# A change to a kernel

A Trainium2 kernel in Tile. Each change is traced through the code before it is run; then its result is given, and at the end why.

## The inputs

From the reference program:

~~~python
D_MODEL = 2048
BATCH = 1
SEQ = 256
DEPTH = 1
EPS = 1e-6
SSD_WIDTH = D_MODEL // 2
SSD_HEAD_DIM = 64
SSD_HEADS = SSD_WIDTH // SSD_HEAD_DIM
SSD_GROUPS = 2
SSD_STATE = 128
SSD_CONV = 4
SSD_CHUNK = 128
ATT_WIDTH = D_MODEL - SSD_WIDTH
ATT_HEAD_DIM = 128
ATT_HEADS = ATT_WIDTH // ATT_HEAD_DIM
ATT_KV_HEADS = 4
IDX_HEADS = 16
IDX_HEAD_DIM = 64
IDX_TOPK_MAX = 256
Q_BLOCK = 128
D_FF = 4 * D_MODEL
MIX_WIDTH = SSD_WIDTH + ATT_WIDTH
DT_COL_SCALE = 0.1
N_Z = SSD_WIDTH
N_BC = SSD_GROUPS * SSD_STATE
CONV_CH = SSD_WIDTH + 2 * N_BC
N_DT = SSD_HEADS
N_Q = ATT_HEADS * ATT_HEAD_DIM
N_KV = ATT_KV_HEADS * ATT_HEAD_DIM
N_QI = IDX_HEADS * IDX_HEAD_DIM
N_KI = IDX_HEAD_DIM
N_WI = IDX_HEADS
IN_SIZES = (N_Z, CONV_CH, N_DT, N_Q, N_KV, N_KV, N_QI, N_KI, N_WI)
IN_WIDTH = N_Z + CONV_CH + N_DT + N_Q + 2 * N_KV + N_QI + N_KI + N_WI
NSA_HEADS = 8
NSA_KV_GROUPS = 2
NSA_HPG = NSA_HEADS // NSA_KV_GROUPS
NSA_HEAD_DIM = 128
NSA_WIDTH = NSA_HEADS * NSA_HEAD_DIM
def setup_inputs(seed=0):
    out = dict(first_inputs(seed))
    for name, value in second_inputs(seed + 1).items():
        if name != "x":
            out[name + "_2"] = value
    return out
def setup_inputs(seed=0):
    import zlib
    import numpy as np
    out = dict(_drawn_inputs(seed))
    spreads = {}
    factors = {'conv_b': 6.872,
     'g_ssd': 4.369,
     'g_q': 8.0,
     'g_k': 8.0,
     'g_kidx': 4.367,
     'g_mlp': 3.142,
     'ln1_w_2': 8.0,
     'cmp_pe_k_2': 114.632,
     'cmp_pe_v_2': 145.752,
     'cmp_w1_k_2': 2.863,
     'cmp_w2_k_2': 3.009,
     'gdn_norm_w_2': 23.385,
     'ln2_w_2': 17.614,
     'ln_f_w_2': 21.956,
     'rel_table_2': 20.045}
    for name, (base, spread) in spreads.items():
        noise = np.random.default_rng([zlib.crc32(name.encode()), seed]).standard_normal(out[name].shape)
        drawn = base * np.exp(spread * noise) if base else spread * noise
        out[name] = jnp.asarray(drawn.astype(out[name].dtype))
    for name, factor in factors.items():
        out[name] = (out[name] * factor).astype(out[name].dtype)
    return out
~~~

## The kernel

This version passes the check below. Parts that the changes do not touch are left out, as marked.

~~~python
import math
from contextlib import ExitStack
import numpy as np
import concourse.bass as bass
import concourse.tile as tile
from concourse import mybir
F32 = mybir.dt.float32
F32R = mybir.dt.float32r
BF16 = mybir.dt.bfloat16
AF = mybir.ActivationFunctionType
OP = mybir.AluOpType
AX = mybir.AxisListType
BIG = 1e30
SENT = -3e38
EPS = 1e-6
def shape_constants():
    p = np.arange(128)[:, None]
    j = np.arange(128)[None, :]
    same = (p // 64) == (j // 64)
    parts = {
        "ident": p == j,
        "utri": p <= j,
# ... lines 23 to 42 left out
    cols, off, at = [], 0, {}
    for k, a in parts.items():
        a = a.astype(np.float32)
        at[k] = (off, a.shape[1])
# ... lines 47 to 49 left out
def build(ctx, tc, I, out, tap=None, upto=99):
    nc = tc.nc
    V, S, G, PE = nc.vector, nc.scalar, nc.gpsimd, nc.tensor
    tap = tap or (lambda *a: None)
    _, at = shape_constants()
    cst = ctx.enter_context(tc.tile_pool(name="cst", bufs=1))
    stp = ctx.enter_context(tc.tile_pool(name="stp", bufs=3))
    whp = ctx.enter_context(tc.tile_pool(name="whp", bufs=4))
    wlp = ctx.enter_context(tc.tile_pool(name="wlp", bufs=4))
    sb = ctx.enter_context(tc.tile_pool(name="sb", bufs=1))
    sm = ctx.enter_context(tc.tile_pool(name="sm", bufs=2))
    pp = ctx.enter_context(tc.tile_pool(name="pp", bufs=2, space=bass.MemoryType.PSUM))
    drp = ctx.enter_context(tc.tile_pool(name="drp", bufs=1, space=bass.MemoryType.DRAM))
    NP, N4, N2, N1 = 7, 17, 16, 5
    def sp(shape, dt=F32, name="sp"):
        return sb.tile(shape, dt, name=name, tag="sp", bufs=NP)
    def s4(shape, dt=F32, name="s4"):
        return sb.tile(shape, dt, name=name, tag="s4", bufs=N4)
    def s2(shape, dt=F32, name="s2"):
        return sb.tile(shape, dt, name=name, tag="s2", bufs=N2)
    def s1(shape, dt=F32, name="s1"):
        return sb.tile(shape, dt, name=name, tag="s1", bufs=N1)
    def tiny(shape, name, bufs=2):
        return sm.tile(shape, F32, name=name, bufs=bufs)
    def psum(kind, shape):
        return pp.tile(shape, F32, name=kind, bufs=2)
    def tok(a):
        return a.rearrange("(t p) d -> p t d", p=128)
    def x_panels():
        return [sp([128, 2, 512], name=f"X{p}") for p in range(4)]
    x_dram = tok(I["x"][0])
    def rows_in(name, parts, eng=nc.scalar):
        t = s2([128, 128], name=name)
        r = 0
        for ap, n in parts:
            eng.dma_start(t[r:r + n, :], ap)
            r += n
        return t
    def vec(name, n):
        a = I[name]
        a = a[0] if len(a.shape) == 2 else a
        return a.rearrange("(k p) -> k p", p=128), n
    def load_x(p):
        x = sp([128, 2, 512], name=f"X{p}")
        nc.sync.dma_start(x, x_dram[:, :, p * 512:(p + 1) * 512])
        return x
    X = [load_x(0)]
    g_in = rows_in("P0", [vec("g_mix", 16)], nc.sync)
    idt = cst.tile([128, 128], F32, name="idt")
    nc.scalar.dma_start(idt, I["consts"][:, :128])
    ident = idt
    C = cst.tile([128, at["hot"][0] - 128], F32, name="C")
    def const(name):
        o, n = at[name]
        return C[:, o - 128:o - 128 + n]
    utri = const("utri")
    ones = cst.tile([128, 128], F32, name="ones")
    V.memset(ones, 1.0)
    mhalf = cst.tile([128, 32], F32, name="mhalf")
    V.memset(mhalf, -0.5)
    warm = cst.tile([128, 1], F32, name="warm")
    S.activation(warm, mhalf[:, :1], AF.Exp)
    def rows(name, parts, r, t=None):
        t = rows_in(name, parts) if t is None else t
        ps = psum("tp", [128, 512])
        PE.transpose(ps[:, :r], t[:r, :], ident[:r, :r])
        o = cst.tile([128, r], F32, name=name + "T")
        V.tensor_copy(o, ps[:, :r])
        return o
    g_mix = rows("P0", None, 16, g_in)
    def b3(ap, n):
        return ap[:, :, None].to_broadcast([ap.shape[0], ap.shape[1], n])
    def mid(ap, n):
        return ap[:, None, :].to_broadcast([ap.shape[0], n, ap.shape[1]])
    def rstd(ss, inv, name, post=None):
        n = ss.shape[1]
        v = tiny([128, n], "rv" + str(n))
        V.tensor_scalar(v, ss, inv, EPS, op0=OP.mult, op1=OP.add)
        r = tiny([128, n], name)
        G.tensor_tensor(r, v, mhalf[:, :n], op=OP.pow)
        if post:
            V.tensor_scalar(r, r, post, None, op0=OP.mult)
        return r
    junk = cst.tile([128, 512], BF16, name="junk")
    def sumsq(dst, src):
        S.activation(junk[:, :src.shape[-1]], src, AF.Square, accum_out=dst)
    def split(ps, hi, lo, gain=None):
        S.activation(hi, ps, AF.Copy, scale=1.0 if gain is None else gain)
        if gain is None:
            V.tensor_tensor(lo, ps, hi.bitcast(F32), op=OP.subtract)
        else:
            V.scalar_tensor_tensor(lo, ps, gain, hi.bitcast(F32), op0=OP.mult, op1=OP.subtract)
    def quarter(name):
        return s4([128, 4, 256], F32R, name + "h"), s4([128, 4, 256], F32R, name + "l")
    def at_k(act):
        return lambda kt: tuple(a[:, kt % 4, :] for a in act[kt // 4])
    def panel(w, r0, KT, c0, n, lhs, order=None, before=None, tail=0):
        ps = [psum(f"mm{t}", [128, 512]) for t in range(2)]
        order = list(order if order is not None else range(KT))
        first, last = order[0], order[-1]
        kc = 4
        late = []
        def mms(t, kt, wa, wb):
            xh, xl = lhs(kt)
            sl = slice(t * 128, t * 128 + 128)
            PE.matmul(ps[t][:, :n], xh[:, sl], wa, start=kt == first, stop=False)
            PE.matmul(ps[t][:, :n], xh[:, sl], wb, start=False, stop=False)
            PE.matmul(ps[t][:, :n], xl[:, sl], wa, start=False, stop=kt == last)
        for i in range(0, len(order), kc):
# ... lines 159 to 161 left out
            s = stp.tile([128, 2048], F32, name="wst")
            nc.sync.dma_start(s[:, :kc * n].rearrange("p (k n) -> p k n", k=kc),
                              w[r0 + k0 * 128:r0 + (k0 + kc) * 128, c0:c0 + n].rearrange("(k p) n -> p k n", p=128))
            for h in range(2):
                a = whp.tile([128, 1024], F32R, name="whi")
                b = wlp.tile([128, 1024], F32R, name="wlo")
# ... lines 168 to 170 left out
                for kk in range(2):
# ... lines 172 to 174 left out
                    if i + 2 * h + kk < len(order) - tail:
                        mms(1, kt, wa, wb)
                    else:
                        late.append((1, kt, wa, wb))
        for m in late:
            mms(*m)
        return ps
    SPAIRS = (2, 4, 6)
    turn = [0]
    def two_forms():
        f = s4([128, 2, 512], name="ff")
        return f[:, 0].rearrange("p (k t c) -> p k t c", k=2, t=2), f[:, 1].rearrange("p (f c) -> p f c", f=4)
    def a_forms(f, forms, j):
        sf = f[1]
        f = f[0]
        V.tensor_tensor(sf[:, 0], f[:, 0, 1], f[:, 1, 1], op=OP.add)
        V.tensor_tensor(sf[:, 2], f[:, 0, 0], f[:, 0, 1], op=OP.subtract)
        V.tensor_tensor(sf[:, 1], sf[:, 0], f[:, 0, 0], op=OP.subtract)
        V.tensor_tensor(sf[:, 3], f[:, 1, 0], sf[:, 1], op=OP.subtract)
        sh, sl = s2([128, 4, 128], F32R, "sfh"), s2([128, 4, 128], F32R, "sfl")
        split(flat(sf), flat(sh), flat(sl))
        forms[j] = sh, sl
    def forms_of(act, pairs):
        forms = {}
        for j in pairs:
            f = two_forms()
            k0 = 2 * (j % 2)
            h, l = (flat(a[:, k0:k0 + 2]).bitcast(F32) for a in act[j // 2])
            V.tensor_tensor(f[0].rearrange("p k t c -> p (k t c)"), h, l, op=OP.add)
            a_forms(f, forms, j)
        return forms
    def wide(w, r0, c0, lhs, forms, order=range(8)):
        ka, kb = (("mm0", "mm1"), ("tp", "sx"))[::1 - 2 * (turn[0] % 2)]
        turn[0] += 1
        B = {}
        for k, names in zip((ka[0], ka[1], kb[0], kb[1]), (("P2", "P3"), ("P4", "E"), ("P1", "P5"), ("P6", "P7"))):
            for b in names:
                B[b] = psum(k, [128, 512])
        ns = len(forms)
        left = {b: 3 * ns + (0 if b in ("P1", "P5", "P6", "P7") else 6 * (8 - ns)) for b in B}
        left["E"] = 6 * (8 - ns)
        total = dict(left)
        def mm(b, x, y):
            PE.matmul(B[b], x, y, start=left[b] == total[b], stop=left[b] == 1)
            left[b] -= 1
        def product(b, xh, xl, wa, wb):
            mm(b, xh, wa)
            mm(b, xh, wb)
            mm(b, xl, wa)
        def parts(src, n=1024):
            a = whp.tile([128, 1024], F32R, name="whi")
            b = wlp.tile([128, 1024], F32R, name="wlo")
            S.activation(a[:, :n], src, AF.Copy)
            V.tensor_tensor(b[:, :n], src, a[:, :n].bitcast(F32), op=OP.subtract)
            return [(a[:, o:o + 512], b[:, o:o + 512]) for o in range(0, n, 512)]
        for j in order:
            s = stp.tile([128, 2048], F32, name="wst")
            nc.sync.dma_start(s.rearrange("p (k n) -> p k n", k=2),
                              w[r0 + j * 256:r0 + j * 256 + 256, c0:c0 + 1024].rearrange("(k p) n -> p k n", p=128))
            if j not in forms:
                for kk in range(2):
                    xh, xl = lhs(2 * j + kk)
                    wl = parts(s[:, kk * 1024:(kk + 1) * 1024])[::-1]
                    for i, l, b in ((0, 1, "P3"), (1, 1, "E"), (0, 0, "P2"), (1, 0, "P4")):
                        h = slice(i * 128, i * 128 + 128)
                        product(b, xh[:, h], xl[:, h], *wl[l])
                continue
            t13 = sp([128, 2, 512], name="t13")
            V.tensor_tensor(t13, s.rearrange("p (k l n) -> p k l n", k=2, l=2)[:, :, 0],
                            s[:, :1024].rearrange("p (l n) -> p l n", l=2)[:, ::-1], op=OP.subtract)
            t24 = sp([128, 2, 512], name="t24")
            V.tensor_tensor(t24[:, 0], s[:, 1024:1536], t13[:, 0], op=OP.subtract)
            V.tensor_tensor(t24[:, 1], s[:, 1536:], t24[:, 0], op=OP.subtract)
            (a1h, a1l), (a2h, a2l) = lhs(2 * j), lhs(2 * j + 1)
            m1, m2 = slice(0, 128), slice(128, 256)
            sh, sl = forms[j]
            def sums(n):
                return sh[:, n - 1], sl[:, n - 1]
            w11, w22 = parts(s[:, 512:1536])
            product("P1", a1h[:, m1], a1l[:, m1], *w11)
            product("P3", *sums(4), *w22)
            u1, u3 = parts(flat(t13))
            product("P5", *sums(1), *u1)
            product("P7", *sums(3), *u3)
            u2, u4 = parts(flat(t24))
            product("P6", *sums(2), *u2)
            product("P4", a2h[:, m2], a2l[:, m2], *u4)
            (w21,) = parts(s[:, 1536:], 512)
            product("P2", a2h[:, m1], a2l[:, m1], *w21)
        return B, ka
    def shared(B):
        p1, u2, u4, v = (s2([128, 512], name=n) for n in ("cp1", "cu2", "cu4", "cv"))
        S.activation(p1, B["P1"], AF.Copy)
        V.tensor_tensor(u2, B["P6"], p1, op=OP.add)
        V.tensor_tensor(u4, B["P5"], u2, op=OP.add)
        V.tensor_tensor(u2, B["P7"], u2, op=OP.add)
        V.tensor_tensor(v, B["P5"], u2, op=OP.add)
        return ((0, 1, u4, B["P3"]), (1, 1, v, B["E"]), (0, 0, p1, B["P2"]), (1, 0, u2, B["P4"]))
    def store_cols(ps, c0, n, r, segs):
        for lo, hi, dst in segs:
            a, b = max(lo, c0), min(hi, c0 + n)
            if a < b:
                for t in range(2):
                    S.activation(dst(t)[:, a - lo:b - lo], ps[t][:, a - c0:b - c0], AF.Copy, scale=r[:, t:t + 1])
    def both(tile_):
        return lambda t: tile_[:, t]
    def cols(start, total, parts):
        base = total // parts // 2 * 2
        sizes = [base] * parts
        left = total - base * parts
        i = 0
        while left > 0:
            step = min(2, left)
            sizes[i] += step
            left -= step
            i += 1
        o = []
        for z in sizes:
            o.append((start, z))
            start += z
        return o
    def x_to_act(x, q, gain, forms=None, p=0):
        for k0 in range(0, 4, 2):
            ps = psum("tp", [128, 512]).rearrange("p (k t c) -> p k t c", k=2, t=2)
            for kk in range(2):
                for t in range(2):
                    PE.transpose(ps[:, kk, t, :], x[:, t, (k0 + kk) * 128:(k0 + kk + 1) * 128], ident)
            if forms is not None and 2 * p + k0 // 2 in SPAIRS:
                f = two_forms()
                for kk in range(2):
                    S.activation(f[0][:, kk], ps[:, kk], AF.Copy, scale=gain[:, k0 + kk:k0 + kk + 1])
                f_to_act(f, q, k0, forms, 2 * p + k0 // 2)
                continue
            for kk in range(2):
                k = k0 + kk
                split(ps[:, kk].rearrange("p t c -> p (t c)"), q[0][:, k], q[1][:, k], gain[:, k:k + 1])
    def f_to_act(f, q, k0, forms, j):
        fv = f[0].rearrange("p k t c -> p (k t c)")
        split(fv, flat(q[0][:, k0:k0 + 2]), flat(q[1][:, k0:k0 + 2]))
        a_forms(f, forms, j)
    def x_rstd(ssx, name):
        ss = tiny([128, 2], "ssr")
        V.tensor_reduce(ss, ssx, axis=AX.X, op=OP.add)
        return rstd(ss, 1.0 / 2048, name)
    def flat(ap):
        return ap.rearrange("p k c -> p (k c)")
    def add_blocks(B, P):
        out_ = shared(B)
        for i, l, part, bank in out_:
            x = X[2 * P + 1 - l][:, i]
            V.tensor_tensor(x, part, x, op=OP.add)
        for i, l, part, bank in out_:
            x = X[2 * P + 1 - l][:, i]
            V.tensor_tensor(x, bank, x, op=OP.add)
    def ffn(act, forms, w_up, w_down, r, after, tail=0):
        for s_ in range(4):
            hT, hforms = [], {}
            for P in range(2):
                B, tags = wide(w_up, 0, s_ * 2048 + P * 1024, at_k(act), forms)
                us = {}
                for i, l, part, bank in shared(B):
                    V.tensor_tensor(part, bank, part, op=OP.add)
                    S.activation(part, part, AF.Relu, scale=r[:, i:i + 1])
                    S.activation(part, part, AF.Square)
                    us[i, l] = part
                for l in (1, 0):
                    q = quarter("hT")
                    p = len(hT)
                    hT.append(q)
                    for k0 in range(0, 4, 2):
                        pt = psum(tags[k0 // 2], [128, 512])
                        pv = pt.rearrange("p (k t c) -> p k t c", k=2, t=2)
                        for kk in range(2):
                            for t in range(2):
                                c = (k0 + kk) * 128
                                PE.transpose(pv[:, kk, t, :], us[t, l][:, c:c + 128], ident)
                        j = 2 * p + k0 // 2
                        if j in SPAIRS:
                            f = two_forms()
                            S.activation(f[0].rearrange("p k t c -> p (k t c)"), pt, AF.Copy)
                            f_to_act(f, q, k0, hforms, j)
                        else:
                            split(pt, flat(q[0][:, k0:k0 + 2]), flat(q[1][:, k0:k0 + 2]))
            for P in range(2):
                if (s_, P) == (3, 1):
                    for p in (2, 3):
                        ps = panel(w_down, s_ * 2048, 16, p * 512, 512, at_k(hT), tail=tail if p == 3 else 0)
                        for t in range(2):
                            V.tensor_tensor(X[p][:, t], ps[t], X[p][:, t], op=OP.add)
                            after(p, t)
                    continue
                B, _ = wide(w_down, s_ * 2048, P * 1024, at_k(hT), hforms)
                add_blocks(B, P)
                if s_ == 3:
                    for p in range(2):
                        for t in range(2):
                            after(p, t)
    ssx = tiny([128, 2, 4], "ssx", bufs=2)
    xn = []
    def next_x(p):
        if p > 0:
            X.append(load_x(p))
        q = quarter("xn")
        x_to_act(X[p], q, g_mix[:, 4 * p:4 * p + 4])
        xn.append(q)
        for t in range(2):
            sumsq(ssx[:, t, p:p + 1], X[p][:, t])
    w_in = I["w_in"][0]
    QI = [sp([128, 1024], name=f"QI{t}") for t in range(2)]
    KW = tiny([128, 2, 80], "KW", bufs=1)
    r = None
    for c0, n in cols(4624, 1104, 3):
        ps = panel(w_in, 0, 16, c0, n, at_k(xn), before=next_x if r is None else None)
# ... lines 388 to 391 left out
    P1 = rows("P1", [vec("g_mlp", 16), vec("ln1_w_2", 16), vec("ln2_w_2", 16),
                     vec("g_ssd", 8), vec("conv_b", 12), vec("g_q", 1), vec("g_k", 1),
                     vec("gdn_norm_w_2", 1), (I["cmp_pe_k_2"][0], 32)], 103)
    g_mlp, g_ln1, g_ln2 = (P1[:, 16 * i:16 * i + 16] for i in range(3))
# ... lines 396 to 399 left out
    P2 = rows("P2", [(I["conv_w"][0].rearrange("j (k p) -> (j k) p", p=128), 48),
                     (I["cmp_pe_v_2"][0], 32)], 80)
    conv_w, pe_v = P2[:, 0:48], P2[:, 48:80]
    P3 = rows("P3", [(I["conv_w_2"][0].rearrange("j (k p) -> (j k) p", p=128), 96)], 96)
    g_ki = cst.tile([128, 1], F32, name="g_ki")
# ... lines 405 to 407 left out
    V.tensor_scalar(conv_w, conv_w, 0.5, None, op0=OP.mult)
    V.tensor_scalar(conv_b, conv_b, 0.5, None, op0=OP.mult)
    V.tensor_scalar(P3, P3, 0.5, None, op0=OP.mult)
    V.tensor_scalar(g_q, g_q, 128 ** -0.5, None, op0=OP.mult)
    def bcast_row(name, n, cols):
        t = cst.tile([128, n], F32, name="b_" + name)
        a = I[name]
        nc.scalar.dma_start(t, bass.AP(tensor=a.tensor, offset=a.offset, ap=[[0, 128], [1, n]]))
        return t
# ... lines 417 to 428 left out
    KD = s1([128, 2, 128], name="KD")
# ... lines 430 to 432 left out
    ps = psum("tp", [128, 512])
# ... lines 434 to 441 left out
        ps = psum("tp", [128, 512])
# ... lines 443 to 479 left out
        V.tensor_tensor(sel, sel, cm, op=OP.add)
# ... lines 481 to 485 left out
    DT = tiny([128, 2, 16], "DT", bufs=1)
    for c0, n in cols(2560, 2064, 5):
        ps = panel(w_in, 0, 16, c0, n, at_k(xn))
# ... lines 489 to 491 left out
        def tmp(k):
            return tiny([128, n], f"{name}{k}", bufs=1)
        ax, e, d, s2_, p = tmp(0), tmp(1), tmp(2), tmp(3), tmp(4)
        V.scalar_tensor_tensor(ax, x, -1.0, x, op0=OP.mult, op1=OP.max)
        S.activation(e, ax, AF.Exp, scale=-1.0)
        V.tensor_scalar(d, e, 2.0, None, op0=OP.add)
        V.reciprocal(d, d)
        V.tensor_tensor(e, e, d, op=OP.mult)
        V.tensor_tensor(s2_, e, e, op=OP.mult)
# ... lines 501 to 503 left out
        V.scalar_tensor_tensor(p, p, 1.0, e, op0=OP.add, op1=OP.mult)
        V.tensor_scalar(ax, x, 0.0, None, op0=OP.max)
        V.scalar_tensor_tensor(dst, p, 2.0, ax, op0=OP.mult, op1=OP.add)
    dts = tiny([128, 2, 16], "dts", bufs=1)
    V.tensor_tensor(DT, DT, mid(dt_bias, 2), op=OP.add)
    softplus(dts.rearrange("p t h -> p (t h)"), DT.rearrange("p t h -> p (t h)"), 32, "sp1")
    adt = tiny([128, 2, 16], "adt", bufs=1)
    V.tensor_tensor(adt, dts, mid(neg_a, 2), op=OP.mult)
# ... lines 512 to 514 left out
    ps = psum("sx", [128, 512])
# ... lines 516 to 535 left out
    for src, dst, gain, nh in ((lambda t: K1[:, t], [kT], g_k, 4), (lambda t: Q1[t], qT, g_q, 8)):
        for j in range(0, nh, 2):
# ... lines 538 to 542 left out
            S.activation(flat(dst[j // 4][:, j % 4:j % 4 + 2]), ps, AF.Copy, scale=gain)
    def softmax_rows(P, ps, bias, nh, nk, guard=False, gate=None, scale=None):
        if scale is None:
            V.tensor_tensor(P, ps, bias, op=OP.add)
# ... lines 547 to 550 left out
        V.tensor_reduce(nm, P, axis=AX.X, op=OP.max, negate=True)
# ... lines 552 to 561 left out
        V.tensor_tensor(P, P, b3(su, nk), op=OP.mult)
    yatt = [quarter("yatt") for _ in range(2)]
    for g in range(4):
        Ps = []
        for t in range(2):
# ... lines 567 to 571 left out
            P = s2([128, 512], name=f"P{t}")[:, :2 * nk].rearrange("p (e c) -> p e c", e=2)
# ... lines 573 to 575 left out
        ps = psum("tp", [128, 512])
# ... lines 577 to 582 left out
        ps = psum("tp", [128, 512])
# ... lines 584 to 586 left out
        ps = psum("sx", [128, 512])
# ... lines 588 to 592 left out
        k0 = 2 * (g % 2)
# ... lines 594 to 617 left out
        V.scalar_tensor_tensor(acc, th, 1.0, acc, op0=OP.add, op1=OP.mult)
        return acc
    def to_tokens(src, t):
        ps = psum("tp", [128, 512])
        for c in range(4):
            PE.transpose(ps[:, c * 128:(c + 1) * 128], src[:, c, t * 128:(t + 1) * 128], ident)
        return ps
    def v8(ap):
        return ap.rearrange("p (h d) -> p h d", d=64)
    xsd, xdt = [], []
    BC = None
    for p in range(3):
        ps = panel(w_in, 0, 16, 1024 + 512 * p, 512, at_k(xn))
# ... lines 631 to 642 left out
        else:
            BC = xc
    Y = xsd
    ps = psum("tp", [128, 512])
# ... lines 647 to 650 left out
    for t in range(2):
        for g in range(2):
# ... lines 653 to 656 left out
            MT = []
            for q in range(2):
                ps = psum("sx", [128, 512])
                E = s2([128, 4, 128], name="E")
# ... lines 661 to 675 left out
            if t == 1:
# ... lines 677 to 680 left out
                ST = s2([128, 512], name="ST")
                S.activation(ST, ps, AF.Copy)
                ps = psum("sx", [128, 512])
                PE.matmul(ps, BC[:, 2 + g, 128:256], ST, start=True, stop=True)
                yo = s2([128, 512], name="yo")
                V.tensor_tensor(v8(yo), v8(ps), b3(ea[:, 8 * g:8 * g + 8], 64), op=OP.mult)
                V.tensor_tensor(Yg, Yg, yo, op=OP.add)
    def silu_cols(ps, t, n, rh, dst):
        S.activation(dst, ps[t][:, :n], AF.Tanh, scale=rh[:, t:t + 1])
        V.scalar_tensor_tensor(dst, dst, 1.0, ps[t][:, :n], op0=OP.add, op1=OP.mult)
    yssd = []
    rh = tiny([128, 2], "rh")
    V.tensor_scalar(rh, r, 0.5, None, op0=OP.mult)
    for g in range(2):
        ps = panel(w_in, 0, 16, 512 * g, 512, at_k(xn))
        ssg = tiny([128, 2], "ssg")
        z = sp([128, 2, 512], name="z")
# ... lines 698 to 706 left out
            V.tensor_scalar(Yg, Yg, rg[:, t:t + 1], None, op0=OP.mult)
        yssd.append(quarter("yssd"))
        x_to_act(Y[g], yssd[g], g_ssd[:, 4 * g:4 * g + 4])
    mix = yssd + yatt
    xn = []
    ssx = tiny([128, 2, 4], "ssx", bufs=2)
    def x_done(p, xn, gain, ssx, xforms):
        q = quarter("xn")
        x_to_act(X[p], q, gain[:, 4 * p:4 * p + 4], xforms, p)
        xn.append(q)
        for t in range(2):
            sumsq(ssx[:, t, p:p + 1], X[p][:, t])
    X = x_panels()
    xforms = {}
    for p in range(4):
        nc.scalar.dma_start(X[p], x_dram[:, :, p * 512:(p + 1) * 512])
    for p in range(2):
        ps = panel(I["w_out"][0], 0, 16, p * 512, 512, at_k(mix), order=list(range(8, 16)) + list(range(8)))
        for t in range(2):
            V.tensor_tensor(X[p][:, t], ps[t], X[p][:, t], op=OP.add)
        x_done(p, xn, g_mlp, ssx, xforms)
    add_blocks(wide(I["w_out"][0], 0, 1024, at_k(mix), forms_of(mix, (6, 0, 2)), (4, 5, 6, 7, 0, 1, 2, 3))[0], 1)
    for p in (2, 3):
        x_done(p, xn, g_mlp, ssx, xforms)
    r = x_rstd(ssx, "r2")
    x2 = []
    ssx2 = tiny([128, 2, 4], "ssx", bufs=2)
    xsave = drp.tile([128, 4, 2, 512], F32, name="xsave")
    def after1(p, t):
        sumsq(ssx2[:, t, p:p + 1], X[p][:, t])
        if t == 1:
            q = quarter("x2")
            x_to_act(X[p], q, g_ln1[:, 4 * p:4 * p + 4])
            x2.append(q)
            nc.scalar.dma_start(xsave[:, p], X[p])
    ffn(xn, xforms, I["w_up"][0], I["w_down"][0], r, after1)
    if upto == 2:
        for p in range(4):
            nc.sync.dma_start(tok(out[0])[:, :, p * 512:(p + 1) * 512], X[p])
        return
    xn = x2
    r = x_rstd(ssx2, "r3")
    rh = tiny([128, 2], "rh")
    V.tensor_scalar(rh, r, 0.5, None, op0=OP.mult)
    w_in2 = I["w_in_2"][0]
    Z2 = [sp([128, 1024], name=f"Z2{t}") for t in range(2)]
    AB = tiny([128, 2, 16], "AB", bufs=1)
    zcols = cols(5656, 1040, 3)
    def z_panel(c0, n):
        ps = panel(w_in2, 0, 16, c0, n, at_k(xn))
        nz = min(n, 6680 - c0)
        for t in range(2):
            silu_cols(ps, t, nz, rh, Z2[t][:, c0 - 5656:c0 - 5656 + nz])
        store_cols(ps, c0, n, r, [(6680, 6696, both(AB))])
    z_panel(*zcols[2])
    gl = tiny([128, 2, 8], "gl", bufs=1)
# ... lines 763 to 765 left out
    V.tensor_tensor(gl, gl, mid(neg_a2, 2), op=OP.mult)
    beta = tiny([128, 2, 8], "beta", bufs=1)
    S.activation(beta, AB[:, :, 8:16], AF.Tanh, scale=0.5)
    V.tensor_scalar(beta, beta, 0.5, 0.5, op0=OP.mult, op1=OP.add)
# ... lines 770 to 775 left out
        ps = psum("sx", [128, 512])
# ... lines 777 to 787 left out
    lv = const("lv")
    def hd(ap):
        return ap.rearrange("p (h d) -> p h d", d=128)
    def to_heads(src):
        ps = psum("tp", [128, 512])
        for i in range(4):
            PE.transpose(ps[:, i * 128:(i + 1) * 128], src[:, i], ident)
        return ps
    ob = []
    Os = [None] * 4
    GD = [None, None]
    St = [None, None]
    def gdn_in(gi):
        qkv = [None] * 3
        kr, rks, rqs = [], [], []
        for part in (1, 0, 2):
            c0 = 2584 + part * 1024 + gi * 512
            ps = panel(w_in2, 0, 16, c0, 512, at_k(xn))
            if gi == 0 and part == 1:
                decays()
            ch = part * 8 + gi * 4
            qkv[part] = conv_group(ps, r, lambda j, c: P3[:, j * 24 + ch + c:j * 24 + ch + c + 1], None)
            if part == 2:
                continue
            for t in range(2):
                pt = to_tokens(qkv[part], t)
                sq = s2([128, 4, 128], name="gsq")
                S.activation(flat(sq), pt, AF.Square)
                ss = tiny([128, 4], "sg")
                V.tensor_reduce(ss, sq, axis=AX.X, op=OP.add)
                if part == 1:
                    kr.append(s2([128, 4, 128], name="kr"))
                    S.activation(flat(kr[t]), pt, AF.Copy)
                    rks.append(rstd(ss, 1.0, f"rk{t}"))
                else:
                    rqs.append(rstd(ss, 1.0, f"rq{t}", 128 ** -0.5))
        GD[gi] = qkv, kr, rks, rqs
    def gdn_unit(gi, t):
# ... lines 826 to 828 left out
        rk_, rq_ = rks[t], rqs[t]
        kb = kr[t]
# ... lines 831 to 835 left out
        V.tensor_tensor(kd, kb, b3(re_, 128), op=OP.mult)
        V.tensor_tensor(kb, kb, b3(rb, 128), op=OP.mult)
# ... lines 838 to 841 left out
        ps = psum("sx", [128, 512])
        D = s2([128, 4, 128], name="D")
# ... lines 844 to 849 left out
        qgT = s2([128, 4, 128], name="qgT")
# ... lines 851 to 855 left out
        A = s2([128, 4, 128], name="A")
        W = s2([128, 4, 128], name="W")
# ... lines 858 to 867 left out
        V.tensor_tensor(Tt, mid(ident, 4), Tt, op=OP.subtract)
        T = s2([128, 4, 128], name="T")
        S.activation(flat(T), to_heads(Tt), AF.Copy)
        for l in range(1, 6):
            b = 1 << l
            m = 128 // (2 * b)
            N = s2([128, 4, 128], name="N")
            V.tensor_tensor(N, A, mid(lv[:, l * 128:(l + 1) * 128], 4), op=OP.mult)
            P = s2([128, 4, 128], name="Pl")
            G.memset(P, 0.0)
            def half(ap, o):
                return ap.rearrange("p (m o b) -> p m o b", o=2, b=b)[:, :, o]
            def halves(ap, o):
                return ap.rearrange("p h (m o b) -> p (h m) o b", o=2, b=b)[:, :, o]
            def packed(ps):
                return ps[:, :256].rearrange("p (hm b) -> p hm b", b=b)
# ... lines 884 to 887 left out
            S.activation(halves(P, 0), packed(ps), AF.Copy)
            ps = psum("sx", [128, 512])
            for i in range(4):
                PE.matmul(ps[:, i * 64:(i + 1) * 64].rearrange("p (m b) -> p m b", b=b), P[:, i], half(Tt[:, i], 1),
                          start=True, stop=True)
            V.tensor_tensor(halves(Tt, 1), halves(Tt, 1), packed(ps), op=OP.subtract)
            if l < 5:
                T = s2([128, 4, 128], name="T")
                S.activation(flat(T), to_heads(Tt), AF.Copy)
        u = vb
        ps = psum("sx", [128, 512])
        for i in range(4):
            PE.matmul(ps[:, i * 128:(i + 1) * 128], Tt[:, i], vb[:, i], start=True, stop=True)
        S.activation(flat(u), ps, AF.Copy)
        wT = kbg
        ps = psum("sx", [128, 512])
        for i in range(4):
            PE.matmul(ps[:, i * 128:(i + 1) * 128], kbg[:, i], Tt[:, i], start=True, stop=True)
        S.activation(flat(wT), ps, AF.Copy)
        O = s2([128, 4, 128], name="O")
        for e in range(2):
            R = slice(64 * e, 64 * e + 64)
            n = 2 * t + e
            if n > 0:
                ps = psum("sx", [128, 512])
                for i in range(4):
                    PE.matmul(ps[R, i * 128:(i + 1) * 128], wT[:, i, R], St[gi][:, i], start=True, stop=True)
                V.tensor_tensor(flat(u[R]), flat(u[R]), ps[R], op=OP.subtract)
            ps = psum("sx", [128, 512])
            for i in range(4):
                if n > 0:
                    PE.matmul(ps[R, i * 128:(i + 1) * 128], qgT[:, i, R], St[gi][:, i], start=True, stop=False)
                PE.matmul(ps[R, i * 128:(i + 1) * 128], W[R, i, R], u[R, i], start=n == 0, stop=True)
            if n < 3:
                ps2 = psum("sx", [128, 512])
                for i in range(4):
                    PE.matmul(ps2[:, i * 128:(i + 1) * 128], kd[R, i], u[R, i], start=True, stop=True)
                Sn = s2([128, 4, 128], name="St")
                if n == 0:
                    V.tensor_copy(flat(Sn), ps2)
                else:
                    for i in range(4):
                        V.scalar_tensor_tensor(Sn[:, i], St[gi][:, i], eG[:, n, 4 * gi + i:4 * gi + i + 1],
                                               ps2[:, i * 128:(i + 1) * 128], op0=OP.mult, op1=OP.add)
                St[gi] = Sn
            V.tensor_tensor(O[R], hd(ps[R]), b3(rq_[R], 128), op=OP.mult)
        Os[2 * gi + t] = O
    gdn_in(0)
    gdn_unit(0, 0)
    gdn_in(1)
    gdn_unit(0, 1)
    gdn_unit(1, 0)
    gdn_unit(1, 1)
    for c0, n in zcols[:2]:
        z_panel(c0, n)
    ho, hn = at["hot"]
    no, nn = at["neg"]
# ... lines 945 to 949 left out
    nc.scalar.dma_start(rel, I["rel_table_2"])
    ps = psum("sx", [128, 512])
    PE.matmul(ps[:8, :384], rel, hot[:32], start=True, stop=True)
    fr = s2([128, 384], name="fr")
    V.tensor_tensor(fr[:8], ps[:8, :384], neg[:8], op=OP.add)
    frd = drp.tile([8, 384], F32, name="frd")
# ... lines 956 to 962 left out
    NQ = [sp([128, 1024], name=f"NQ{t}") for t in range(2)]
# ... lines 964 to 966 left out
    GA = tiny([128, 2, 24], "GA", bufs=1)
    def nsa_panel(c0, n, before=None):
        ps = panel(w_in2, 0, 16, c0, n, at_k(xn), before=before)
        store_cols(ps, c0, n, r, [(0, 1024, lambda t: NQ[t]), (1024, 1536, both(KVc)), (1536, 2048, both(KVs)),
                                  (2048, 2560, both(KVw)), (2560, 2584, both(GA))])
# ... lines 972 to 974 left out
    def head_T(dst, src, j0, scale=1.0):
        ps = psum("tp", [128, 512])
        pv = ps.rearrange("p (k t c) -> p k t c", k=2, t=2)
        for kk in range(2):
            for t in range(2):
                PE.transpose(pv[:, kk, t], src(t)[:, (j0 + kk) * 128:(j0 + kk + 1) * 128], ident)
        S.activation(flat(dst), ps, AF.Copy, scale=scale)
# ... lines 982 to 998 left out
    def mlp_up(u, w1):
        ps = psum("mm0", [128, 512])
        def part(i):
            s_ = stp.tile([128, 2048], F32, name="wst")
            nc.sync.dma_start(s_.rearrange("p (k n) -> p k n", k=8),
                              w1[i * 1024:(i + 1) * 1024].rearrange("(k p) n -> p k n", p=128))
            for h in range(2):
                a = whp.tile([128, 1024], F32R, name="whi")
                b = wlp.tile([128, 1024], F32R, name="wlo")
# ... lines 1008 to 1019 left out
        ps = psum("sx", [128, 512])
# ... lines 1021 to 1024 left out
        V.tensor_tensor(y, x, x, op=OP.mult)
        V.tensor_scalar(y, y, 0.044715, 1.0, op0=OP.mult, op1=OP.add)
        V.tensor_tensor(y, y, x, op=OP.mult)
        S.activation(y, y, AF.Tanh, scale=math.sqrt(2 / math.pi))
        V.scalar_tensor_tensor(y, y, 1.0, x, op0=OP.add, op1=OP.mult)
        ps = psum("tp", [128, 512])
# ... lines 1031 to 1035 left out
    def mlp_w2(w2):
        w2s = s1([128, 2, 128], name="w2s")
        nc.scalar.dma_start(w2s, w2.rearrange("(k p) n -> p k n", p=128))
        return w2s
    def mlp_prep():
        fs = []
        for j0, pe in ((0, pe_k), (2, pe_v)):
            cT = s2([128, 2, 256], name="cT")
            head_T(cT, lambda t: KVc[:, t], j0)
            fs.append(mlp_in(cT, pe))
        return fs
# ... lines 1047 to 1055 left out
    def up_next(c):
        next(ups)()
    nsa_panel(*nsa_cols[3])
    S.activation(GA, GA, AF.Tanh, scale=0.5)
    V.tensor_scalar(GA, GA, 0.5, 0.5, op0=OP.mult, op1=OP.add)
    nsa_panel(*nsa_cols[4], before=up_next)
    nsa_panel(*nsa_cols[5], before=up_next)
    for gi in range(2):
        obq = quarter("ob")
        ob.append(obq)
        for t in range(2):
            O = Os[2 * gi + t]
# ... lines 1068 to 1079 left out
    ps = psum("sx", [128, 512])
# ... lines 1081 to 1085 left out
    ps = psum("sx", [128, 512])
# ... lines 1087 to 1103 left out
    for t in range(2):
        nv = 7 + 8 * t
        off = 159 if t == 0 else 31
        P = tiny([128, 8, 15], f"Pc{t}", bufs=1)
        V.memset(P, 0.0)
        ps = psum("sx", [128, 512])
# ... lines 1110 to 1118 left out
        V.tensor_reduce(nm, Pv, axis=AX.X, op=OP.max, negate=True)
        V.tensor_scalar(nm, nm, 1e20, None, op0=OP.min)
        V.tensor_tensor(Pv, Pv, b3(nm, nv), op=OP.add)
        S.activation(Pv, Pv, AF.Exp)
        su = tiny([128, 8], "suc")
        V.tensor_reduce(su, Pv, axis=AX.X, op=OP.add)
# ... lines 1125 to 1127 left out
        V.tensor_tensor(Pv, Pv, b3(su, nv), op=OP.mult)
        Pc.append(P)
    oa = []
    for g in range(2):
        oq = quarter("oa")
        oa.append(oq)
        for e2 in range(0, 4, 2):
            PT = []
            for br, (kT_, KV) in enumerate(((ksT, KVs), (kwT, KVw))):
                Ps = []
                for t in range(2):
# ... lines 1139 to 1143 left out
                    P = s2([128, 512], name=f"NP{t}")[:, :2 * nk].rearrange("p (e c) -> p e c", e=2)
# ... lines 1145 to 1178 left out
    M = []
    for p in range(4):
        ps = panel(w_in2, 0, 16, 8744 + p * 512, 512, at_k(xn))
# ... lines 1182 to 1184 left out
        ps = panel(I["w_pb_2"][0], 0, 8, p * 512, 512, at_k(ob))
# ... lines 1186 to 1189 left out
    forms = forms_of(xn, SPAIRS)
    for P in range(2):
        B, _ = wide(w_in2, 0, 6696 + P * 1024, at_k(xn), forms)
# ... lines 1193 to 1197 left out
        for p in (2 * P, 2 * P + 1):
            ps = panel(I["w_pa_2"][0], 0, 8, p * 512, 512, at_k(oa))
            for t in range(2):
                th = ths[p, t]
                V.scalar_tensor_tensor(th, th, 1.0, ps[t], op0=OP.add, op1=OP.mult)
                V.tensor_tensor(M[p][:, t], M[p][:, t], th, op=OP.add)
            q = quarter("mT")
            for k0 in range(0, 4, 2):
                pt = psum("tp", [128, 512])
                pv = pt.rearrange("p (k t c) -> p k t c", k=2, t=2)
                for kk in range(2):
                    for t in range(2):
                        PE.transpose(pv[:, kk, t], M[p][:, t, (k0 + kk) * 128:(k0 + kk + 1) * 128], ident)
                split(pt, flat(q[0][:, k0:k0 + 2]), flat(q[1][:, k0:k0 + 2]), 0.5)
            M[p] = q
    X = x_panels()
    for p in range(4):
        nc.scalar.dma_start(X[p], xsave[:, p])
    xn = []
    xforms = {}
    ssx = tiny([128, 2, 4], "ssx", bufs=2)
    forms = forms_of(M, SPAIRS)
    for P in range(2):
        add_blocks(wide(I["w_o_2"][0], 0, P * 1024, at_k(M), forms)[0], P)
        for p in (2 * P, 2 * P + 1):
            x_done(p, xn, g_ln2, ssx, xforms)
    r = x_rstd(ssx, "r4")
    tap("x3", X[0])
    ssf = tiny([128, 2, 4], "ssx", bufs=2)
    lnf = I["ln_f_w_2"]
    g_f = []
    def after2(p, t):
        if t == 0:
            g_f.append(s2([128, 512], name="lnf"))
# ... lines 1232 to 1242 left out
        S.activation(X[0][:, t], X[0][:, t], AF.Copy, scale=rf)
        nc.sync.dma_start(o[:, :512], X[0][:, t])
        V.tensor_scalar(X[1][:, t], X[1][:, t], rf, None, op0=OP.mult)
        nc.sync.dma_start(o[:, 512:1024], X[1][:, t])
        S.activation(X[2][:, t], X[2][:, t], AF.Copy, scale=rf)
        nc.sync.dma_start(o[:, 1024:1536], X[2][:, t])
    ffn(xn, xforms, I["w_up_2"][0], I["w_down_2"][0], r, after2, tail=8)
_INS = ["x", "g_mix", "w_in", "conv_w", "conv_b", "dt_bias", "a_log", "d_skip", "g_ssd", "g_q", "g_k", "g_kidx",
        "w_out", "g_mlp", "w_up", "w_down", "rel_table_2", "ln1_w_2", "w_in_2", "cmp_pe_k_2", "cmp_pe_v_2",
        "cmp_w1_k_2", "cmp_w2_k_2", "cmp_w1_v_2", "cmp_w2_v_2", "conv_w_2", "a_log_2", "dt_bias_2",
        "gdn_norm_w_2", "w_pa_2", "w_pb_2", "w_o_2", "ln2_w_2", "w_up_2", "w_down_2", "ln_f_w_2"]
def kernel(**inputs):
    import concourse.bacc as bacc
    from concourse.bass_utils import run_bass_kernel_spmd
    nc = bacc.Bacc("TRN2", target_bir_lowering=False, num_devices=1)
    arrays, aps = {}, {}
    for name in _INS + ["consts"]:
        a = shape_constants()[0] if name == "consts" else np.ascontiguousarray(inputs[name])
        arrays[f"in_{name}_dram"] = a
        aps[name] = nc.dram_tensor(f"in_{name}_dram", a.shape, mybir.dt.from_np(a.dtype), kind="ExternalInput").ap()
    out = nc.dram_tensor("out_0_dram", (1, 256, 2048), F32, kind="ExternalOutput").ap()
# ... lines 1264 to 1268 left out
~~~

## The check

Each version is built for the chip and then run in the instruction-level simulator with its race detector on. The run must end, and the outputs must be finite and agree with the reference within bounds. A version can fail by a data race, a semaphore race, a deadlock, NaN or inf, wrong values, a read of memory that it has not written, or a refusal by the build. The simulator fills memory that was never written with NaN and refuses most reads of bytes that still belong to an earlier tile. Tile gives a tile its slot at its first write; tiles of one tag take their slots in the order in which the code first writes them, while other ready work may be reordered; a deadlock over slots is found when the kernel is built.

## Change 1, to the kernel above

~~~diff
--- before.py
+++ after.py
@@ -203,14 +203,15 @@
             V.tensor_tensor(f[0].rearrange("p k t c -> p (k t c)"), h, l, op=OP.add)
             a_forms(f, forms, j)
         return forms
-    def wide(w, r0, c0, lhs, forms, order=range(8)):
+    def wide(w, r0, c0, lhs, forms, order=range(8), spairs=None, hooks={}):
         ka, kb = (("mm0", "mm1"), ("tp", "sx"))[::1 - 2 * (turn[0] % 2)]
         turn[0] += 1
         B = {}
         for k, names in zip((ka[0], ka[1], kb[0], kb[1]), (("P2", "P3"), ("P4", "E"), ("P1", "P5"), ("P6", "P7"))):
             for b in names:
                 B[b] = psum(k, [128, 512])
-        ns = len(forms)
+        spairs = tuple(forms) if spairs is None else spairs
+        ns = len(spairs)
         left = {b: 3 * ns + (0 if b in ("P1", "P5", "P6", "P7") else 6 * (8 - ns)) for b in B}
         left["E"] = 6 * (8 - ns)
         total = dict(left)
@@ -228,14 +229,16 @@
             V.tensor_tensor(b[:, :n], src, a[:, :n].bitcast(F32), op=OP.subtract)
             return [(a[:, o:o + 512], b[:, o:o + 512]) for o in range(0, n, 512)]
         for j in order:
+            if j in hooks:
+                hooks[j]()
             s = stp.tile([128, 2048], F32, name="wst")
             nc.sync.dma_start(s.rearrange("p (k n) -> p k n", k=2),
                               w[r0 + j * 256:r0 + j * 256 + 256, c0:c0 + 1024].rearrange("(k p) n -> p k n", p=128))
-            if j not in forms:
+            if j not in spairs:
                 for kk in range(2):
                     xh, xl = lhs(2 * j + kk)
                     wl = parts(s[:, kk * 1024:(kk + 1) * 1024])[::-1]
-                    for i, l, b in ((0, 1, "P3"), (1, 1, "E"), (0, 0, "P2"), (1, 0, "P4")):
+                    for i, l, b in ((0, 0, "P2"), (0, 1, "P3"), (1, 0, "P4"), (1, 1, "E")):
                         h = slice(i * 128, i * 128 + 128)
                         product(b, xh[:, h], xl[:, h], *wl[l])
                 continue
@@ -269,7 +272,7 @@
         V.tensor_tensor(u4, B["P5"], u2, op=OP.add)
         V.tensor_tensor(u2, B["P7"], u2, op=OP.add)
         V.tensor_tensor(v, B["P5"], u2, op=OP.add)
-        return ((0, 1, u4, B["P3"]), (1, 1, v, B["E"]), (0, 0, p1, B["P2"]), (1, 0, u2, B["P4"]))
+        return ((0, 0, p1, B["P2"]), (0, 1, u4, B["P3"]), (1, 0, u2, B["P4"]), (1, 1, v, B["E"]))
     def store_cols(ps, c0, n, r, segs):
         for lo, hi, dst in segs:
             a, b = max(lo, c0), min(hi, c0 + n)
@@ -326,11 +329,16 @@
         for i, l, part, bank in out_:
             x = X[2 * P + 1 - l][:, i]
             V.tensor_tensor(x, bank, x, op=OP.add)
-    def ffn(act, forms, w_up, w_down, r, after, tail=0):
+    def ffn(act, forms, w_up, w_down, late, after, tail=0):
+        r = None
+        def hook():
+            nonlocal r
+            r = late()
         for s_ in range(4):
             hT, hforms = [], {}
             for P in range(2):
-                B, tags = wide(w_up, 0, s_ * 2048 + P * 1024, at_k(act), forms)
+                B, tags = wide(w_up, 0, s_ * 2048 + P * 1024, at_k(act), forms, spairs=SPAIRS,
+                               hooks={2: hook} if r is None else {})
                 us = {}
                 for i, l, part, bank in shared(B):
                     V.tensor_tensor(part, bank, part, op=OP.add)
@@ -726,9 +734,10 @@
             V.tensor_tensor(X[p][:, t], ps[t], X[p][:, t], op=OP.add)
         x_done(p, xn, g_mlp, ssx, xforms)
     add_blocks(wide(I["w_out"][0], 0, 1024, at_k(mix), forms_of(mix, (6, 0, 2)), (4, 5, 6, 7, 0, 1, 2, 3))[0], 1)
-    for p in (2, 3):
-        x_done(p, xn, g_mlp, ssx, xforms)
-    r = x_rstd(ssx, "r2")
+    def late1():
+        for p in (2, 3):
+            x_done(p, xn, g_mlp, ssx, xforms)
+        return x_rstd(ssx, "r2")
     x2 = []
     ssx2 = tiny([128, 2, 4], "ssx", bufs=2)
     xsave = drp.tile([128, 4, 2, 512], F32, name="xsave")
@@ -739,7 +748,7 @@
             x_to_act(X[p], q, g_ln1[:, 4 * p:4 * p + 4])
             x2.append(q)
             nc.scalar.dma_start(xsave[:, p], X[p])
-    ffn(xn, xforms, I["w_up"][0], I["w_down"][0], r, after1)
+    ffn(xn, xforms, I["w_up"][0], I["w_down"][0], late1, after1)
     if upto == 2:
         for p in range(4):
             nc.sync.dma_start(tok(out[0])[:, :, p * 512:(p + 1) * 512], X[p])
@@ -913,11 +922,14 @@
                 for i in range(4):
                     PE.matmul(ps[R, i * 128:(i + 1) * 128], wT[:, i, R], St[gi][:, i], start=True, stop=True)
                 V.tensor_tensor(flat(u[R]), flat(u[R]), ps[R], op=OP.subtract)
+            if n > 0:
+                ps = psum("sx", [128, 512])
+                for i in range(4):
+                    PE.matmul(ps[R, i * 128:(i + 1) * 128], qgT[:, i, R], St[gi][:, i], start=True, stop=True)
+                S.activation(flat(O[R]), ps[R], AF.Copy)
             ps = psum("sx", [128, 512])
             for i in range(4):
-                if n > 0:
-                    PE.matmul(ps[R, i * 128:(i + 1) * 128], qgT[:, i, R], St[gi][:, i], start=True, stop=False)
-                PE.matmul(ps[R, i * 128:(i + 1) * 128], W[R, i, R], u[R, i], start=n == 0, stop=True)
+                PE.matmul(ps[R, i * 128:(i + 1) * 128], W[R, i, R], u[R, i], start=True, stop=True)
             if n < 3:
                 ps2 = psum("sx", [128, 512])
                 for i in range(4):
@@ -930,7 +942,9 @@
                         V.scalar_tensor_tensor(Sn[:, i], St[gi][:, i], eG[:, n, 4 * gi + i:4 * gi + i + 1],
                                                ps2[:, i * 128:(i + 1) * 128], op0=OP.mult, op1=OP.add)
                 St[gi] = Sn
-            V.tensor_tensor(O[R], hd(ps[R]), b3(rq_[R], 128), op=OP.mult)
+            if n > 0:
+                V.tensor_tensor(flat(O[R]), ps[R], flat(O[R]), op=OP.add)
+            V.tensor_tensor(O[R], O[R] if n > 0 else hd(ps[R]), b3(rq_[R], 128), op=OP.mult)
         Os[2 * gi + t] = O
     gdn_in(0)
     gdn_unit(0, 0)
@@ -1217,11 +1231,16 @@
     xforms = {}
     ssx = tiny([128, 2, 4], "ssx", bufs=2)
     forms = forms_of(M, SPAIRS)
-    for P in range(2):
-        add_blocks(wide(I["w_o_2"][0], 0, P * 1024, at_k(M), forms)[0], P)
-        for p in (2 * P, 2 * P + 1):
+    add_blocks(wide(I["w_o_2"][0], 0, 0, at_k(M), forms)[0], 0)
+    wo = I["w_o_2"][0]
+    def first_half():
+        for p in range(2):
             x_done(p, xn, g_ln2, ssx, xforms)
-    r = x_rstd(ssx, "r4")
+    add_blocks(wide(wo, 0, 1024, at_k(M), forms, hooks={2: first_half})[0], 1)
+    def late2():
+        for p in (2, 3):
+            x_done(p, xn, g_ln2, ssx, xforms)
+        return x_rstd(ssx, "r4")
     tap("x3", X[0])
     ssf = tiny([128, 2, 4], "ssx", bufs=2)
     lnf = I["ln_f_w_2"]
@@ -1246,7 +1265,7 @@
         nc.sync.dma_start(o[:, 512:1024], X[1][:, t])
         S.activation(X[2][:, t], X[2][:, t], AF.Copy, scale=rf)
         nc.sync.dma_start(o[:, 1024:1536], X[2][:, t])
-    ffn(xn, xforms, I["w_up_2"][0], I["w_down_2"][0], r, after2, tail=8)
+    ffn(xn, xforms, I["w_up_2"][0], I["w_down_2"][0], late2, after2, tail=8)
 _INS = ["x", "g_mix", "w_in", "conv_w", "conv_b", "dt_bias", "a_log", "d_skip", "g_ssd", "g_q", "g_k", "g_kidx",
         "w_out", "g_mlp", "w_up", "w_down", "rel_table_2", "ln1_w_2", "w_in_2", "cmp_pe_k_2", "cmp_pe_v_2",
         "cmp_w1_k_2", "cmp_w2_k_2", "cmp_w1_v_2", "cmp_w2_v_2", "conv_w_2", "a_log_2", "dt_bias_2",
~~~

### Trace

1. Hunks in order.
- `wide`: gains `spairs`, `hooks`; `ns` counts `spairs`; a hook runs before the weight load of its j; classical products go P2, P3, P4, E. It touches the 8 PSUM banks of tags mm0, mm1, tp, sx.
- `shared`: the returned tuple is reordered.
- `ffn`: takes `late`; its first `wide` gets `hooks={2: hook}`, which sets `r`.
- After `w_out`: `x_done` for panels 2 and 3 and `x_rstd` move into `late1`, thus into the first up-projection.
- `gdn_unit`: the `qgT`·St product gets its own sx tile, copied to O, then added.
- `w_o_2`: the loop is unrolled; panels 0 and 1 are done by `first_half` inside the second `wide`; panels 2 and 3 by `late2` inside the second `ffn`.

2. Counts in `wide`. With `spairs=SPAIRS`, `ns` = 3, so P2, P3 and P4 get 3*3 + 6*5 = 39 matmuls, E gets 30, and P1, P5, P6, P7 get 9. By hand, each of the five classical j gives 2 kk × 3 = 6 to each of P2, P3, P4, E; each of the three pair j gives 3 to each of the seven products. These agree, so `start` and `stop` fall on the first and last matmul. Where `spairs` is None, `tuple(forms)` is taken at entry, as before.

3. Could `len(forms)` have been wrong in the new place? At entry to the first ffn, `xforms` holds only j = 2, from p = 1, k0 = 0 (2*1+0). Pairs 4 and 6 come from p = 2 and 3. The explicit `spairs=SPAIRS` covers that, and `sh, sl = forms[j]` at j = 4 is read after the hook ran at j = 2. Likewise `at_k(act)` indexes `act[kt // 4]`: j = 0 to 3 use kt 0 to 7, so `act[0]` and `act[1]`; j = 4 uses kt 8, so `act[2]`, appended by the hook to the same list. The name order is sound.

4. Closures: `late1` reads `xn`, `ssx` and `xforms` of `build`. It is called in the first ffn, before `xn = x2` and before `ssx` is rebound. `late2` sees the new lists. `r` in `ffn` is set before `shared(B)` is consumed with `scale=r[:, i:i + 1]`. The later `hooks={}` follows from `r` no longer being None. In `first_half`, X[0] and X[1] were finished by `add_blocks(..., 0)`, whose `2 * P + 1 - l` gives 1 and 0.

5. Which PSUM slots does the hook use? `x_done` calls `x_to_act`, which does `ps = psum("tp", [128, 512])` for each k0: two tp tiles for each panel, four in `late1`. `psum` gives each tag `bufs=2`. Four tags × 2 = 8 tiles of 512 fp32, one 2 KiB bank each, and the Trainium skill's PSUM page gives a partition exactly 8 banks. No spare bank exists.

6. Which tags does `wide` hold at j = 2? The choice is `(("mm0", "mm1"), ("tp", "sx"))[::1 - 2 * (turn[0] % 2)]`. Even turn: `ka` = (mm0, mm1), `kb` = (tp, sx). Odd turn: step -1, so `ka` = (tp, sx), `kb` = (mm0, mm1). The banks P2 and P3 take `ka[0]`; P4 and E take `ka[1]`; P1, P5 take `kb[0]`; P6, P7 take `kb[1]`.

7. Turn of the first hooked call. The printed calls run: `w_out` at turn 0, then the first ffn's up-projection at turn 1. The earlier printed projections use `panel`, and the w_in column ranges printed (4624 on, 2560 on, 1024 + 512p, 512g) already cover all 5728 columns, leaving no w_in range for an earlier `wide`. Turn 1 is odd, so P2 and P3 are tp tiles, P4 and E are sx tiles.

8. Trips. j = 0 is not in SPAIRS: kk = 0 runs `product("P2", ...)`, its first write, which takes one tp slot, and `product("P3", ...)` takes the other. P4 and E take both sx slots. j = 1 adds to the same four. At j = 2 the hook runs. Its first `PE.transpose(ps[:, kk, t, :], ...)` is the first write of a third tp tile.

9. Can P2 or P3 be released before that? Each still needs matmuls. P2 has had 12 of 39 and ends at j = 7; its read is the later add of `bank` after `shared(B)`. P3 also ends at j = 7. A release waits for all accessors, so neither slot is free at j = 2.

10. Could the scheduler run the rest of P2 first, and the hook's transposes after? At j = 4, `lhs(8)` yields `act[2]`, and `forms[4]` the sums; both are split from f, whose values come from the hook's tp tile `ps`. At j = 7, `lhs(14)` yields `act[3]`, again from hook transposes. So P2's last matmul needs the hook tile, and the hook tile needs P2's slot or P3's. The cycle consists of data and slots, so reordering cannot break it. Nor can the hook tile come ahead of P2: tiles of one tag are first written in code order, and P2 and P3 precede it.

11. Does the second site avoid it? Turns: 1 after `w_out`; each ffn adds 4*4 - 1 = 15, since `(3, 1)` uses `panel`, giving 16; the two w_in2 calls give 18. The first `w_o_2` call is turn 18, unhooked; the second is turn 19, odd, with `first_half` at j = 2. There P2 and P3 hold tp again. Its operands are M, complete already, so no data edge runs from the hook to P2, but the hook tile sits between P2's writes in trace order. Whether matmuls may overtake it is not needed for the finding. The second ffn's hooked call is turn 20, even: tp belongs to P1 and P5, first written after the hook, so that one is free of the cycle. This shows the parity is what decides.

12. `gdn_unit`, partly left out. For n > 0 the new tile takes an sx slot, is filled, is read by `S.activation(flat(O[R]), ps[R], AF.Copy)` and can be released. Then `ps` and `ps2` use two slots as before. `V.tensor_tensor(flat(O[R]), ps[R], flat(O[R]), op=OP.add)` has one PSUM input and one SBUF input, within the one-PSUM-tensor limit for VectorE. R is rows 0–63 or 64–127; O[R] is written by the copy before the add, and for n = 0 by the scaling from `hd(ps[R])`. The W matmuls write disjoint columns, each with start and stop together, so clearing the bank's bits harms no open group. The sum is the same mathematically.

13. The `shared` order only permutes independent (i, l) outputs. In `ffn`, `us` is keyed by (i, l), and `add_blocks` picks X by l, so the values do not move.

14. Weighing: the GDN split, the counts and the name order close. The hook in the first up-projection asks for a third tp tile while P2 and P3 own both slots, and their completion depends on that tile through `act[2]`, `act[3]` and `forms[4]`. That holds on every schedule and should be met when slots are assigned at build time. The forecast is a deadlock over the tp slots.

Verdict before the run: it deadlocks (chance of passing: 4 in 100).

### Result

The version deadlocked.

~~~text
DeadlockException: Deadlock detected!
Tile tp_3749 (needed by I-3750, InstMatmult from kernel.py::304) is waiting for a slot of tag 'tp' (without tag= or offset=, a tile's tag is its name) of pool 'pp' (bufs=2); all of that tag's slots are held by tp_3671, tp_3672.
Tile whi_3939 (needed by I-3941, InstActivation from kernel.py::228) is waiting for a slot of tag 'whi' (without tag= or offset=, a tile's tag is its name) of pool 'whp' (bufs=4); all of that tag's slots are held by whi_3900, whi_3910, whi_3920, whi_3930.
Tile wst_4120 (needed by I-4121, InstDMACopy from kernel.py::235) is waiting for a slot of tag 'wst' (without tag= or offset=, a tile's tag is its name) of pool 'stp' (bufs=3); all of that tag's slots are held by wst_3937, wst_3971, wst_4015.
If the tiles on a line above must be live at the same time, raise bufs= for their tag or give some of them another tag.
  line 1283, in kernel: with tile.TileContext(nc) as tc, ExitStack() as ctx:
~~~

## Trying a fix

Steps 7 to 10 found it. tp_3749 is the first hook tile and I-3750 its transpose; holders tp_3671 and tp_3672 are P2 and P3 at turn 1. The whi and wst lines follow from the stall. Hooked calls, turn 19 included, must leave tp to `kb`.

~~~diff
--- before.py
+++ after.py
@@ -205,5 +205,5 @@
         return forms
     def wide(w, r0, c0, lhs, forms, order=range(8), spairs=None, hooks={}):
-        ka, kb = (("mm0", "mm1"), ("tp", "sx"))[::1 - 2 * (turn[0] % 2)]
+        ka, kb = (("mm0", "mm1"), ("tp", "sx"))[::1 if hooks else 1 - 2 * (turn[0] % 2)]
         turn[0] += 1
         B = {}
~~~

In hooked calls P2 and P3 now take mm0, and P1 and P5 take tp only after the hook at j = 2. Unhooked calls keep their tags. Consecutive calls may reuse mm0, but their earlier readers precede them in the code. Peaks stay within limits: 17 s4 tiles (`xn` 8, `hT` 8, one `ff`) and 16 s2 tiles in `ffn`. The partly hidden GDN split remains the main risk. Chance of passing: 87 in 100.

The patched version passed the check.

The patched version passed, so the check no longer meets the deadlock; it was not run on a chip. This cures the fault: all three hooked calls still run their hook at j = 2, with `tp` free of P2 and P3. It gives up the tag rotation around hooked calls: turns 0, 1 and 2, and again 18, 19 and 20, all put P2 and P3 on mm0. The `gdn_unit` split was not tested alone.

## Why change 1 failed

With `bufs=2`, a third tile of a tag waits until an earlier one has had its last use, and the code that frees the earlier one may not depend on the third. The rule comes from the message and the code. Before the change, `x_done` ran between the `wide` calls: no bank of the coming call was yet written, and the readers of the call before stood earlier in the code.

On a chip. The build stops while the instructions are being ordered, so no program exists and nothing reaches a chip.

The trace in hindsight. Steps 7 to 10 decided it, and the recount agrees: 3*3 + 6*5 = 39 for P2, P3 and P4, 30 for E, four transpose tiles in `late1`, and turns 18, 19 and 20 for the `w_o_2` calls and the second ffn.

Step 11 left open whether `first_half` at turn 19 would also block, and the run did not reach an answer, because the build stopped at the first site. The code gives one. `first_half` first writes s2 tiles for pair 2, after its transposes. The s2 tiles of `shared` come later in the same tag, and `add_blocks` adds P2 and P3 to X only after adding those parts. So P2 and P3 could not be released before the hook had its `tp` tiles, even though M was complete. The patched version changes the tags at that call too.

The split in `gdn_unit` (step 12, partly on left-out lines) stays in the patched version and passed as part of it.

To carry over. When producer code is moved into the middle of an accumulation loop, list, for each tag from which the moved code takes a tile, the tiles open at that point, for each parity of any tag rotation. Where they hold all the slots of that tag, check whether freeing each of them needs what the moved code produces, through data or through slot order. Open tiles of a tag that the moved code does not use may wait for its data, as P2 and P3 on `mm0` do in the patched version.
